# A change to a kernel

A Trainium2 kernel in raw Bass. Each change is traced through the code before it is run; then its result is given, and at the end why.

## The inputs

From the reference program:

~~~python
D_MODEL = 1024
BATCH = 1
SEQ = 512
DEPTH = 2
DEC_BATCH = 8
DEC_SEQ = 1
PAST_LEN = 4096
PAGE_SIZE = 128
N_EVEN = (DEPTH + 1) // 2
N_ODD = DEPTH // 2
CHUNK = 64
CONV_W = 4
EPS = 1e-6
DN_HEADS = 4
DN_DK = 128
DN_DV = 128
DN_QK = DN_HEADS * DN_DK
DN_V = DN_HEADS * DN_DV
DN_CONV_DIM = 2 * DN_QK + DN_V
SSM_HEADS = 8
SSM_P = 64
SSM_INNER = SSM_HEADS * SSM_P
SSM_GROUPS = 2
SSM_N = 128
SSM_CONV_DIM = SSM_INNER + 2 * SSM_GROUPS * SSM_N
MIX_EVEN = DN_V + SSM_INNER
IN_EVEN = DN_CONV_DIM + 2 * DN_HEADS + DN_V + SSM_INNER + SSM_CONV_DIM + SSM_HEADS
GLA_HEADS = 4
GLA_DK = 128
GLA_DV = 256
GLA_K = GLA_HEADS * GLA_DK
GLA_V = GLA_HEADS * GLA_DV
GLA_LR = 16
GLA_NORMALIZER = 16.0
IN_ODD = 2 * GLA_K + 2 * GLA_V + GLA_LR
PEER_HEADS = 8
PEER_DQ = 256
PEER_NKEYS = 128
PEER_TOPK = 16
PEER_N = PEER_NKEYS * PEER_NKEYS
PEER_BLOCK = 256
kernel_name = "hybrid_gdn_ssd_gla_peer_step"
~~~

The reference program's inputs, by name, type and shape:

~~~text
x_prompt: float32 [1, 512, 1024]
x_sample: float32 [8, 1, 1024]
state_dn_conv: float32 [1, 8, 3, 1536]
state_dn: float32 [1, 8, 4, 128, 128]
state_ssm_conv: float32 [1, 8, 3, 1024]
state_ssm: float32 [1, 8, 8, 64, 128]
state_gla: float32 [1, 8, 4, 128, 256]
ln_mix: float32 [2, 1024]
ln_ffn: float32 [2, 1024]
ln_final: float32 [1024]
w_in_even: float32 [1, 1024, 3600]
w_out_even: float32 [1, 1024, 1024]
dn_conv_w: float32 [1, 4, 1536]
dn_a_log: float32 [1, 4]
dn_dt_bias: float32 [1, 4]
dn_norm_w: float32 [1, 128]
ssm_conv_w: float32 [1, 4, 1024]
ssm_conv_b: float32 [1, 1024]
ssm_a_log: float32 [1, 8]
ssm_dt_bias: float32 [1, 8]
ssm_d: float32 [1, 8]
ssm_norm_w: float32 [1, 512]
w_in_odd: float32 [1, 1024, 3088]
gla_w_gate2: float32 [1, 16, 512]
gla_b_gate: float32 [1, 512]
gla_norm_w: float32 [1, 256]
w_out_odd: float32 [1, 1024, 1024]
peer_w_q: float32 [2, 1024, 2048]
peer_keys1: float32 [2, 8, 128, 128]
peer_keys2: float32 [2, 8, 128, 128]
peer_u: float32 [2, 16384, 1024]
peer_v: float32 [2, 16384, 1024]
~~~

## The kernel

This version passes the check below. Parts that the changes do not touch are left out, as marked.

~~~python
import concourse.bass as bass
from concourse import mybir
from contextlib import ExitStack
P = 128
D = 1024
KD = D // P
NP_TOK = 512
NS_TOK = 8
T = 520
EPS = 1e-6
NKEY = 128
TOPK = 16
PH = 8
NEXP = NKEY * NKEY
NPICK = PH * TOPK
RING = 7
SMALL = 8
DIAGS = 4
WSLOTS = 3
STEPS = 139
LEVELS = 7
GC = 32
BIG = 1e30
IDENT, ONES, CAUSAL, STRICT, LEVEL0 = 0, 1, 2, 3, 4
GLAMASK = LEVEL0 + LEVELS
NMASK = GLAMASK + 1
NLOADS = 11
GEMMS = [("even_in", 28), ("even_out", 8), ("query0", 16), ("odd_in", 24), ("odd_out", 8), ("query1", 16)]
BLOCKS = dict(GEMMS)
BASE = {name: sum(b for _, b in GEMMS[:k]) for k, (name, _) in enumerate(GEMMS)}
NBLOCKS = sum(BLOCKS.values())
S = 4
PAIR_AT = (0, 256)
PAIR_N = (256, 264)
MAXN = 264
TILE_AT = (0, 128, 256, 384, 512)
ROWS = (P, P, P, P, NS_TOK)
ORDER = [(name, p) for names in (("even_in", "even_out", "query0"), ("odd_in", "odd_out", "query1"))
         for p in range(2) for name in names]
FIRST_BLOCK = {k: sum(BLOCKS[n] for n, _ in ORDER[:i]) for i, k in enumerate(ORDER)}
UNITS = [(L, t) for L in range(2) for t in range(4)]
CHOICES = [(L, t) for L in range(2) for t in (0, 1, 2, 3, S)]
SAMPLE = (4, 9)
SAMPLE_FROM, SAMPLE_STEP = 72, 7
def picks(t):
    order = []
    for k in range(NPICK):
        i, rest = divmod(k - SAMPLE_FROM, SAMPLE_STEP)
        if t == 3 and rest == 0 and 0 <= i < NS_TOK:
            order.append((S, i))
        order.append((t, k))
    return order
PICKS = [picks(t) for _, t in UNITS]
COUNT = [len(order) for order in PICKS]
FIRST = [sum(COUNT[:u]) for u in range(len(UNITS) + 1)]
SAMPLE_G = [[FIRST[4 * L + 3] + PICKS[3].index((S, i)) for i in range(NS_TOK)] for L in range(2)]
KEPT = ((0, 1, 16), (1, 4, 8), (4, 8, 4), (8, 16, 1))
ROW_AT = [0, 16, 24, 32, 40, 44, 48, 52] + list(range(56, 64))
NCAND = 64
SHARE = {0: "21111111", 1: "11123100", 2: "01221112", 3: "22100000", 4: "01221111", 5: "11222100"}
WHICH = ((), (2,), (1, 3), (1, 2, 3), (0, 1, 2, 3))
ASIDE = [t != S and u in SHARE and 0 < k < NPICK - 1 and k % 4 in WHICH[int(SHARE[u][k // 16])]
         for u in range(len(UNITS)) for t, k in PICKS[u]]
SUMMED = [sum(ASIDE[:g]) for g in range(len(ASIDE) + 1)]
TURNED = [g - n for g, n in enumerate(SUMMED)]
HAS_ASIDE = [any(ASIDE[FIRST[u]:FIRST[u + 1]]) for u in range(len(UNITS))]
HSLOT = (0, 1, 0, 1, 2)
HTOK = [4 * L + (1, 2, 3, 4, 3)[t] for L, t in CHOICES]
ENDS = [SAMPLE_G[L][-1] + 1 if t == S else FIRST[4 * L + t + 1] for L, t in CHOICES]
BEFORE = [[ENDS[v] for v in range(w) if HSLOT[CHOICES[v][1]] == HSLOT[CHOICES[w][1]]][-1:] for w in range(len(CHOICES))]
GROUP = 2
def best_no(u):
    return u + PH // GROUP
def score_no(u, h=PH - 1):
    return h + 1 if u == 0 else PH + u
END = 1 << 30
EVEN_B, ODD_A, ODD_B = 0, 260, 521
RATE = {"even_in": 4, "even_out": 5, "query0": 5, "odd_in": 4, "odd_out": 4, "query1": 5}
LEAD = 2
SPREAD_LEAD = 3
TOPK_AT = [(-1, 1, -1), (0, 3, 127), (195, 3, 255), (256, 4, 383), (298, 6, 440),
           (434, 2, 519), (521, 4, 647), (711, 3, 775), (777, 2, 890), (856, 6, 960)]
def even_slot(p, off):
    return min(EVEN_B + off, FIRST[2] - 1) if p else -1
def odd_slot(p, off):
    return min(ODD_B + off, FIRST[6] - 1) if p else min(ODD_A + off, FIRST[4] - 1)
def topk_slot(u, off):
    at, _, limit = TOPK_AT[u]
    return -1 if u == 0 else min(at + off, limit)
BESIDE = (2, 7)
QUARTER = 20
def part_off(u, q):
    return step_off(u, QUARTER * q) - 2
def step_off(u, i):
    return 5 + i // TOPK_AT[u][1]
AHEAD = 8
IN_ORDER = (list(range(28)), list(range(20, 28)) + list(range(20)))
def done_off(name, j):
    return (KD * j + KD - 1) // RATE[name]
def in_slot(p, i, c=KD - 1, more=0):
    return even_slot(1, E_IN + (KD * (i - AHEAD) + c) // RATE["even_in"] + more) if p and i >= AHEAD else -1
def in_place(p, j):
    return IN_ORDER[p].index(j)
E_IN, E_SCAN, E_SCAN_LEN = 3, 50, 37
E_SAMPLE, E_MIX, E_OUT, E_QUERY = 124, 160, 171, 190
SKEW = 8
O_NORM, O_IN, O_GK, O_SCAN, O_SCAN_LEN = 0, 13, 62, 70, 20
O_SAMPLE = 111
O_MIX, O_OUT, O_QUERY = (112, 153), (122, 163), (144, 185)
L2, SAMPLE_L2, MIX, ODD_MIX = (1, 3), 4, (2, 5), (6, 7)
SQ_L2, SQ_SAMPLE, SQ_MIX, SQ_ODD = (1, 4), 5, (3, 7), (8, 9)
class Strand:
    def __init__(self, work):
        self.work = work
        self.slot = next(work, END)
    def upto(self, now):
        while self.slot <= now:
            self.slot = next(self.work, END)
def build_program(nc, io):
    f32, u32 = mybir.dt.float32, mybir.dt.uint32
    ALU = mybir.AluOpType
    ACT = mybir.ActivationFunctionType
    X = mybir.AxisListType.X
    with ExitStack() as ctx:
        def sb(name, shape, dt=f32):
            return ctx.enter_context(nc.sbuf_tensor(name, shape, dt))
        sems = {}
        def sem(name):
            if name not in sems:
                sems[name] = ctx.enter_context(nc.semaphore(name))
            return sems[name]
        xT = sb("xT", [P, KD, T])
        wring = sb("wring", [P, WSLOTS, KD, P])
        masks = sb("masks", [P, NMASK, P])
        ln = sb("ln", [P, 5, KD])
        iota = sb("iota", [P, TOPK])
        oneh = sb("oneh", [P, NS_TOK * NS_TOK])
        eps = sb("eps", [P, 6])
        conv_w = sb("conv_w", [P, 20, 4])
        conv_b = sb("conv_b", [P, 20])
        small_w = sb("small_w", [P, KD, 16])
        glr_w = sb("glr_w", [P, KD, 16])
        small_b = sb("small_b", [P, 16])
        a_log = sb("a_log", [P, 12])
        head_w = sb("head_w", [P, 16])
        gate2 = sb("gate2", [17, 512])
        pack = sb("pack", [P, 176])
        ps = ctx.enter_context(nc.psum_tensor("ps", [P, 8, 512], f32))
        ident = masks[:, IDENT, :]
        ones = masks[:, ONES, :]
        causal = masks[:, CAUSAL, :]
        def mask4(k):
            return masks[:, k:k + 1, :].to_broadcast([P, 4, P])
        def bank4(bank):
            return ps[:, bank, :].rearrange("p (h i) -> p h i", h=4)
        ring = sb("ring", [P, RING, 2 * D])
        htok = sb("htok", [P, 3, D])
        otok = sb("otok", [P, D])
        diag = sb("diag", [P, DIAGS, P])
        picked = sb("picked", [P, 2, NPICK], u32)
        gates = sb("gates", [P, 2, NPICK])
        ids = sb("ids", [P, 2, NPICK])
        tail_gate = sb("tail_gate", [P, NS_TOK])
        tail_pick = sb("tail_pick", [P, NS_TOK], u32)
        pre = sb("pre", [P, SMALL])
        act_v = sb("act_v", [P, SMALL])
        gated = sb("gated", [P, SMALL])
        hT = sb("hT", [P, KD, MAXN])
        state = sb("state", [P, 1024])
        s_dn = state[:, 0:512].rearrange("p (h c) -> p h c", h=4)
        s_ssm = state[:, 512:1024]
        s_gla = state[:, :].rearrange("p (h c) -> p h c", h=4)
        KEEP = 8912
        keep = sb("keep", [P, KEEP])
        SCRATCH = 11400
        scratch = sb("scratch", [P, SCRATCH])
        class Region:
            def __init__(self, of, size, at=0):
                self.of, self.at, self.end = of, at, size
            def take(self, *shape, dt=f32):
                n = 1
                for x in shape:
                    n *= x
                v = self.of[:, self.at:self.at + n]
                self.at += n
                assert self.at <= self.end, (self.at, self.end)
                if dt != f32:
                    v = v.bitcast(dt)
                if len(shape) == 2:
                    v = v.rearrange("p (a b) -> p a b", a=shape[0])
                if len(shape) == 3:
                    v = v.rearrange("p (a b c) -> p a b c", a=shape[0], b=shape[1])
                return v
        ev = Region(keep, KEEP)
        conv = ev.take(20, MAXN)
        gz = ev.take(8, MAXN)
        hist = ev.take(20, 3)
        tail_c = ev.take(3, 20)
        g_raw = ev.take(5, 16)
        g_abs = ev.take(5, 16)
        g_sp = ev.take(5, 16)
        g12 = ev.take(5, 12)
        beta = ev.take(5, 4)
        neg_a = ev.take(12)
        norm_at = ev.at
        stage = ev.take(2, MAXN + 3)
        ends = ev.take(20, 3 + NS_TOK)
        x_new = ends[:, :, 3:3 + NS_TOK]
        root_rows = ev.take(MAXN)
        sample_sq = stage[:, 0, 0:8 * NS_TOK].rearrange("p (h b) -> p h b", h=8)
        def scan_temps(sc):
            return [sc.take(12, P), sc.take(12, P)] + [sc.take(4, P) for _ in range(11)] + \
                [sc.take(4, 512), sc.take(2, P), sc.take(12), sc.take(12), sc.take(12), sc.take(4), sc.take(8)]
        temps = (scan_temps(Region(scratch, SCRATCH)),
                 scan_temps(Region(ring[:, :, :].rearrange("p r d -> p (r d)"), RING * 2 * D)))
        SCAN_BANKS = ((0, 1, 2, 3, 7), (4, 5, 6, 7, 3), (2, 3, 4, 5, 6))
        cv = Region(scratch, SCRATCH)
        buf_c = cv.take(3, 20, NS_TOK)
        new_c = cv.take(3, 20, NS_TOK)
        acc_c = cv.take(20, NS_TOK)
        tmp_c = cv.take(20, NS_TOK)
        sq_qk = Region(scratch, SCRATCH, cv.at).take(8, 256)
        sq8 = Region(scratch, SCRATCH, 9000).take(8, MAXN)
        sm = Region(scratch, 9000)
        sm_dn = sm.take(32, P)
        sm_ssm = sm.take(NS_TOK, 512)
        sm_r = sm.take(4, NS_TOK)
        sm_xd = sm.take(4, NS_TOK)
        sm_val = sm.take(24)
        sm_diag = sm.take(NS_TOK, 24)
        sm_bc = sm.take(NS_TOK, 24)
        od = Region(keep, KEEP)
        oproj = od.take(24, MAXN)
        glrT = od.take(MAXN)
        gk = od.take(2, 512)
        assert od.at <= norm_at
        nm = Region(keep, KEEP, norm_at)
        nsq = nm.take(2, MAXN)
        nacc = nm.take(MAXN)
        nrt = nm.take(MAXN)
        early = Region(htok[:, 2, :], D)
        early_sq = early.take(2, MAXN)
        early_acc = early.take(MAXN)
        early_rt = early_sq[:, 0, :]
        def norm_tiles(k, p):
            return (early_sq, early_acc, early_rt) if (k, p) == (0, 1) else (nsq, nacc, nrt)
        ok = Region(scratch, SCRATCH)
        (bt, dm, dl, e_q, e_k, e_b, kc, ko, gatt, qt, kt, qb) = [ok.take(4, P) for _ in range(12)]
        vtok = ok.take(8, P)
        gk2 = ok.take(2, 512)
        sm_a = ok.take(4, NS_TOK)
        sm_a2 = ok.take(4, NS_TOK)
        sm_q = ok.take(4, NS_TOK)
        states = [s_gla] + [ok.take(4, 256) for _ in range(3)] + [s_gla]
        og = Region(scratch, SCRATCH)
        sm_gla = [og.take(8, 256) for _ in range(2)]
        o_sq = og.take(8, MAXN)
        assert og.at <= 8192
        tk = Region(scratch, SCRATCH)
        query = tk.take(2 * PH, MAXN)
        keys = tk.take(2 * PH, NKEY)
        score = tk.take(2 * PH, NKEY)
        eq = score.rearrange("p a b -> p (a b)").rearrange("p (h c) -> p h c", h=PH)
        cand_at = tk.at
        cand = tk.take(PH, NCAND)
        late = Region(scratch, cand_at + PH * TOPK * TOPK, tk.at)
        tk.at = late.end
        posu = late.take(PH, TOPK, dt=u32)
        posf = late.take(PH, TOPK)
        diff = late.take(PH, TOPK)
        ssum = late.take(PH)
        first_of = late.take(PH, TOPK)
        row_of = late.take(PH, TOPK)
        topv = tk.take(2 * PH, TOPK)
        topi = tk.take(2 * PH, TOPK, dt=u32)
        topf = tk.take(2 * PH, TOPK)
        bests = tk.take(PH, TOPK)
        bestj = tk.take(PH, TOPK, dt=u32)
        zq = Region(scratch, tk.at, cand_at).take(2 * PH, P)
        zq_own = scratch[:, cand_at:cand_at + 2 * PH * (P + NS_TOK)]\
            .rearrange("p (k c) -> p k c", c=P + NS_TOK)[:, :, 0:NS_TOK]
        sk = Region(scratch, cand_at, cand_at - 2 * PH * NKEY)
# ... lines 283 to 302 left out
        FINAL = ((0, 256, 6, 784), (256, 128, 7, 908))
# ... lines 304 to 310 left out
        ROWS_AT = FIRST[7] + 20
        LAST_NO = 10
        def norm_no(k, p):
            return 8 + p if k == 4 else 4 * (k // 2) + 2 * p + k % 2
        def sum_no(k, p):
            return p if k == 0 else 2 if (k, p) == (1, 0) else norm_no(k, p)
        def squares_no(k, p):
            return sum_no(k, p) - 1
        def norm_cols(k, p):
            return FINAL[p][0:2] if k == 4 else (PAIR_AT[p], PAIR_N[p])
        def norm_slot(k, p):
            if k == 4:
                return lambda off: FINAL[p][3] + off
            if k < 2:
                return lambda off: even_slot(p, E_OUT + off) if k else -1
            base = O_NORM if k == 2 else O_OUT[p]
            return lambda off: odd_slot(p, base + off)
        def square_off(k, c):
            return c if k % 2 == 0 else done_off(("even_out", "odd_out")[k // 2], c) + 1
        def even_scan(n):
            return lambda off: even_slot(1, E_SCAN + E_SCAN_LEN * (n % 2) + off) if n > 1 else off
        def side_by_side(scan):
            first, second = Strand(scan(0)), Strand(scan(1))
            for v in range(E_SCAN_LEN + SKEW + 1):
                first.upto(v)
                second.upto(v - SKEW)
        def odd_scan(n):
            return lambda off: odd_slot(n // 2, O_SCAN + O_SCAN_LEN * (n % 2) + off)
# ... lines 339 to 345 left out
            def params():
                n = 0
                for dst, src in ((conv_w[:, :, :], io["conv_w"]), (conv_b[:, :], io["conv_b"]),
                                 (small_w[:, :, :], io["small_w"]), (small_b[:, :], io["small_b"].to_broadcast([P, 16])),
                                 (a_log[:, :], io["a_log"].to_broadcast([P, 12])), (masks[:, 2:, :], io["masks"][:, 2:, :]),
                                 (xT[:, :, 256:T], io["xT"][:, :, 256:T]), (glr_w[:, :, :], io["glr_w"]),
                                 (head_w[:, :], io["head_w"]), (gate2[:, :], io["gate2"]), (pack[:, :], io["pack"])):
                    sp.dma_start(dst, src).then_inc(sem("params"), 16)
                    n += 1
                assert n == NLOADS
# ... lines 356 to 372 left out
        def _(pool):
            LAG = RING
            def even(p):
                def at(off):
                    return even_slot(p, off + LAG)
# ... lines 378 to 421 left out
                def at(off):
                    return odd_slot(p, off + LAG)
# ... lines 424 to 445 left out
            def mixers():
                for layer in (even, odd):
                    for p in range(2):
                        yield from layer(p)
                for p in range(2):
                    yield norm_slot(4, p)(20 + LAG)
                    pool.wait_ge(sem("h_ready"), norm_no(4, p) + 1)
                    c0, n = norm_cols(4, p)
                    pool.dma_start(io["o_y"][:, :, c0:c0 + n], y_out[p]).then_inc(sem("y_stored"), 16)
# ... lines 455 to 481 left out
            pool.wait_ge(sem("gla_stored"), 16)
            pool.wait_ge(sem("gla_chunk_stored0"), 32)
            pool.wait_ge(sem("gla_chunk_stored1"), 32)
            pool.wait_ge(sem("y_stored"), 16 * 3)
        @block.tensor
        def _(pe):
            def mm(out, lhsT, rhs, start=True, stop=True):
                return pe.matmul(out, lhsT, rhs, start=start, stop=stop)
            def norm(k, p):
                n = norm_cols(k, p)[1]
                yield norm_slot(k, p)(square_off(k, KD - 1) + 1)
                pe.wait_ge(sem("squares_added"), (squares_no(k, p) + 1) * KD)
                mm(ps[:, 2, 0:n], ones, nacc[:, 0:n]).then_inc(sem("ssq_ready"), 1)
            def first_norm():
                pe.wait_ge(sem("base_loaded"), 32)
                for c in (0, 1, 2, 3, 5):
                    if c in (0, 2):
                        pe.wait_ge(sem("first_squares"), c // 2 + 1)
                    elif c in (1, 3):
                        pe.wait_ge(sem("other_squares"), c // 2 + 1)
                    else:
                        pe.wait_ge(sem("other_squares"), 3)
                    last = mm(ps[:, 2, 0:256], ones, first_sq[:, c, :], c == 0, c == 5)
                last.then_inc(sem("ssq_ready"), 1)
            def early_sum():
                pe.wait_ge(sem("squares_added"), (squares_no(0, 1) + 1) * KD)
                mm(ps[:, 6, 0:MAXN], ones, early_acc).then_inc(sem("ssq_ready"), 1)
            def first_rows():
                pe.wait_ge(sem("score_ready"), score_no(0))
                for t in range(2):
                    for c in range(KD):
                        last = pe.transpose(ps[:, 4 + 2 * t + c // 4, (c % 4) * P:(c % 4 + 1) * P],
                                            hT[:, c, t * P:(t + 1) * P], ident)
                    last.then_inc(sem("htok_mm"), 1)
            def first_scores(h):
                pe.wait_ge(sem("keys_loaded"), 16)
                pe.wait_ge(sem("gemm_free"), FIRST_BLOCK["query0", 0] + 2 * h + 2)
                if h >= 4:
                    pe.wait_ge(sem("score_ready"), score_no(0, h - 4))
                for k in (2 * h, 2 * h + 1):
                    last = mm(ps[:, 4 + h % 4, (k % 2) * P:(k % 2 + 1) * P], query[:, k, 0:P], keys[:, k, :])
                last.then_inc(sem("score_mm"), 1)
            def head_sums(out, squares, heads, first=True, final=True):
                for i, h in enumerate(heads):
                    last = mm(out, oneh[:, NS_TOK * h:NS_TOK * h + NS_TOK], squares(i),
                              first and i == 0, final and i == len(heads) - 1)
                if final:
                    last.then_inc(sem("sums_ready"), 1)
            def head_rows(outs, n):
                for h, out in enumerate(outs):
                    last = mm(out, ident[0:NS_TOK, h:h + 1].to_broadcast([NS_TOK, P]), root_rows[0:NS_TOK, 0:n])
                last.then_inc(sem("rows_ready"), 1)
            def even_gates(p, i):
                if p == 0 and i == 0:
                    pe.wait_ge(sem("params"), 16 * NLOADS)
                if p and i == 0:
                    pe.wait_ge(sem("score_ready"), score_no(1))
                rows = NS_TOK if i == 2 else P
                for c in range(KD):
                    last = mm(ps[0:rows, 4, 16 * i:16 * i + 16], hT[:, c, i * P:i * P + rows], small_w[:, c, :],
                              c == 0, c == KD - 1)
                if i == 1 + p:
                    last.then_inc(sem("gates_mm"), 1)
            def beside_even_in(p, j):
                if j in range(3, 5 + p):
                    even_gates(p, j - 3)
                if j == 14:
                    pe.wait_ge(sem("sq_ready"), SQ_L2[p])
                    head_sums(ps[0:NS_TOK, 5, 0:256], lambda b: sq_qk[:, b, :], range(8))
                if j == 18:
                    pe.wait_ge(sem("gates_read"), p + 1)
                    pe.wait_ge(sem("inverse"), L2[p])
                    head_rows([ps[:, 4 + b // 2, (b % 2) * 256:(b % 2) * 256 + 256] for b in range(8)], 256)
# ... lines 555 to 586 left out
            def scan_even(n):
                slot = even_scan(n)
                q, m = n % 2, n // 2
                A, B, C, E, G = SCAN_BANKS[min(n, 2)]
# ... lines 591 to 593 left out
                def col(b):
                    return conv[:, b, at:at + P]
# ... lines 596 to 701 left out
            ROW_BANK = (2, 3, 6, 7)
            def sample_even():
                def slot(off):
                    return even_slot(1, E_SAMPLE + 4 + off)
# ... lines 706 to 785 left out
            ADDED = ((2, 7), (5, 6))
# ... lines 787 to 812 left out
                def added(c):
                    for h in range(4):
                        last = mm(ps[:, ADDED[c % 2][h // 2], (h % 2) * 256:(h % 2) * 256 + 256],
                                  ko[c * GC:(c + 1) * GC, h, :],
                                  vtok[c * GC:(c + 1) * GC, 2 * h:2 * h + 2, :].rearrange("p a b -> p (a b)"))
                    last.then_inc(sem("added_mm"), 1)
# ... lines 819 to 845 left out
                def slot(off):
                    return odd_slot(1, O_SAMPLE + off + 2)
# ... lines 848 to 905 left out
            def mixers():
                pe.wait_ge(sem("eps_ready"), 1)
                for layer in (even, odd):
                    for p in range(2):
                        yield from layer(p)
                for p in range(2):
                    yield from norm(4, p)
            def last_rows(g):
                if g == ROWS_AT:
                    for c in range(KD):
                        last = pe.transpose(ps[:, 4 + c // 4, (c % 4) * P:(c % 4 + 1) * P],
                                            xT[:, c, TILE_AT[3]:TILE_AT[3] + P], ident)
                    last.then_inc(sem("htok_mm"), 1)
                if g == SAMPLE_G[1][-1] + 5:
                    sample_columns(1)
            def sample_columns(L):
                pe.wait_ge(sem("sample_out"), L + 1)
                for c in range(KD):
                    last = pe.transpose(ps[:, 2, c * NS_TOK:(c + 1) * NS_TOK], htok[0:NS_TOK, 2, c * P:(c + 1) * P],
                                        ident[0:NS_TOK, 0:NS_TOK])
                if L:
                    last.then_inc(sem("out_mm"), 1)
                return last
# ... lines 929 to 979 left out
            def spread(L, b):
                if b == 0:
                    pe.wait_ge(sem("tail_chosen"), L + 1)
                    pe.wait_ge(sem("htok_ready"), HTOK[5] if L == 0 else HTOK[9])
                    pe.wait_ge(sem("root_ready"), norm_no(3, 0) + 1 if L == 0 else norm_no(4, 1) + 1)
                if b >= 2:
                    pe.wait_ge(sem("dotted"), SAMPLE_G[L][b - 2] + 1)
                for h in range(2):
                    last = mm(ps[:, 4 + 2 * (b % 2) + h, :], ident[0:NS_TOK, b:b + 1].to_broadcast([NS_TOK, P]),
                              htok[0:NS_TOK, 2, 512 * h:512 * h + 512])
                last.then_inc(sem("spread"), 1)
# ... lines 991 to 1032 left out
        def _(act):
            def f(out, in_, func, **k):
                return act.activation(out, in_, func, **k)
# ... lines 1036 to 1047 left out
            def first_norm():
                act.wait_ge(sem("eps_ready"), 1)
                f(act_v[:, 0:1], eps[:, 0:1], ACT.Sqrt)
                for c in (0, 2, 4, 6, 7):
                    act.wait_ge(sem(f"x_loaded{c // 4}"), 16)
                    f(first_sq[:, c, :], xT[:, c, 0:256], ACT.Square).then_inc(sem("first_squares"), 1)
                root(0, 0)
                act.wait_ge(sem("params"), 16 * NLOADS)
            def root(k, p):
                n = norm_cols(k, p)[1]
                act.wait_ge(sem("ssq_ready"), sum_no(k, p) + 1)
                f(norm_tiles(k, p)[2][:, 0:n], ps[:, 6 if (k, p) == (0, 1) else 2, 0:n], ACT.Sqrt, scale=1.0 / D, bias=eps[:, 0:1]).then_inc(sem("root_ready"), 1)
            def norm(k, p):
                slot = norm_slot(k, p)
                for c in range(KD):
                    yield slot(square_off(k, c))
                    square(k, p, c)
                yield slot(square_off(k, KD - 1) + 2)
                root(k, p)
            def copy(name, p, j, dst):
                b = FIRST_BLOCK[name, p] + j
                act.wait_ge(sem("gemm_done"), b + 1)
                f(dst, ps[:, 2 + b % 2, 0:PAIR_N[p]], ACT.Copy).then_inc(sem("gemm_free"), 1)
            def first_scores(h):
                act.wait_ge(sem("score_mm"), score_no(0, h))
                f(score[:, 2 * h:2 * h + 2, :].rearrange("p k i -> p (k i)"),
                  ps[:, 4 + h % 4, 0:2 * P], ACT.Copy).then_inc(sem("score_ready"), 1)
            def first_exp(group):
                act.wait_ge(sem("best_diff"), group + 1)
                v = diff[:, group * GROUP:(group + 1) * GROUP]
                f(v, v, ACT.Exp).then_inc(sem("best_exp"), 1)
            def query_copies(L, p, slot, off):
                for j in range(2 * PH):
                    yield slot(p, off + done_off(f"query{L}", j) + 1)
                    if p and j == 0:
                        for name, count in ((("even_stored", 64),), (("gla_chunk_stored0", 32), ("gla_chunk_stored1", 32)))[L]:
                            act.wait_ge(sem(name), count)
                    copy(f"query{L}", p, j, query[:, j, 0:PAIR_N[p]])
                    if L == 0 and p == 0 and j and j % 2 == 0:
                        first_scores(j // 2 - 1)
                if L == 0 and p == 0:
                    first_scores(PH - 1)
                    c0, n = norm_cols(0, 1)
                    act.wait_ge(sem("htok_mm"), 2)
                    for c in range(KD):
                        f(hT[:, c, 0:n], xT[:, c, c0:c0 + n], ACT.Copy, scale=ln[:, 0, c:c + 1]).then_inc(sem("half_scaled"), 1)
                    for t in range(2):
                        f(htok[:, t, :].rearrange("p (b i) -> p b i", b=2), ps[:, 4 + 2 * t:6 + 2 * t, :], ACT.Copy)\
                            .then_inc(sem("htok_ready"), 1)
                    for group in range(PH // GROUP - 1):
                        first_exp(group)
            def roots(count, in_, scale, bias):
                act.wait_ge(sem("sums_ready"), count)
                f(root_rows[0:NS_TOK, 0:in_.shape[1]], in_, ACT.Sqrt, scale=scale, bias=bias).then_inc(sem("roots_ready"), 1)
            R8 = slice(0, NS_TOK)
            def gates_even(p):
                r = slice(2 * p, 2 * p + 2 + p)
                act.wait_ge(sem("gates_abs"), p + 1)
                f(g_abs[:, r], g_abs[:, r], ACT.Exp, scale=-1.0).then_inc(sem("gates_exp"), 1)
                if p == 0:
                    f(neg_a, a_log[:, :], ACT.Exp)
                act.wait_ge(sem("gates_exp"), p + 1)
                f(g_abs[:, r], g_abs[:, r], ACT.Ln, bias=eps[:, 2:3])
                f(beta[:, r], g_raw[:, r, 12:16], ACT.Sigmoid).then_inc(sem("gates_act"), 1)
            def scan_even(n):
                slot = even_scan(n)
                q, m = n % 2, n // 2
                A, B, C, E, G = SCAN_BANKS[min(n, 2)]
                (dec, erow, nmat, qkt, kbt, kout, vb, pmat, xmat, vt, qi, xd, xo, nl, btk, eend, gct, egc, b_e, d_end) = temps[n == 1]
                kb, wt, vn = vt, vt, xmat
                yield slot(5)
                act.wait_ge(sem(f"dec_ready{q}"), m + 1)
                f(dec, dec, ACT.Exp)
                f(egc, gct, ACT.Exp)
                f(erow, ps[:, A:A + 3, :].rearrange("p b (h i) -> p (b h) i", h=4), ACT.Exp).then_inc(sem(f"erow_ready{q}"), 1)
                for l in range(1, LEVELS):
                    yield slot(12 + 3 * (l - 1))
                    act.wait_ge(sem(f"vt_mm{q}"), 6 * m + l)
                    f(vt, bank4(A), ACT.Copy).then_inc(sem(f"vt_ready{q}"), 1)
                yield slot(29)
                act.wait_ge(sem(f"end_mm{q}"), 4 * m + 1)
                f(wt, bank4(E), ACT.Copy, scale=-1.0).then_inc(sem(f"end_copied{q}"), 1)
                yield slot(30)
                act.wait_ge(sem(f"end_mm{q}"), 4 * m + 2)
                f(vn, bank4(A), ACT.Copy).then_inc(sem(f"end_copied{q}"), 1)
            def conv_silu(p, i):
                act.wait_ge(sem("conv_done"), 20 * p + 4 * i + 4)
                x = conv[:, 4 * i:4 * i + 4, 0:256]
                f(x, x, ACT.Silu).then_inc(sem("conv_silu"), 1)
            def even(p):
                n = PAIR_N[p]
                if p == 0:
                    first_norm()
                for i, j in enumerate(IN_ORDER[p]):
                    yield in_slot(p, i, more=1)
                    b = FIRST_BLOCK["even_in", p] + i
                    if j < 20:
                        if 20 * p + j >= 2:
                            act.wait_ge(sem("conv_done"), 20 * p + j - 1)
                        act.wait_ge(sem("gemm_done"), b + 1)
                        f(conv[:, j, 0:256], ps[:, 2 + b % 2, 0:256], ACT.Identity, scale=conv_w[:, j, 3:4], bias=conv_b[:, j:j + 1])
                        if p:
                            f(ends[:, j, :], ps[:, 2 + b % 2, 253:264], ACT.Copy)
                        else:
                            f(hist[:, j, :], ps[:, 2 + b % 2, 253:256], ACT.Copy)
                        copy("even_in", p, i, stage[:, j % 2, 3:3 + n])
                    else:
                        if p == 0:
                            square(0, 1, j - 20)
                        act.wait_ge(sem("gemm_done"), b + 1)
                        f(gz[:, j - 20, 0:n], ps[:, 2 + b % 2, 0:n], ACT.Copy if p else ACT.Silu).then_inc(sem("gemm_free"), 1)
                        if p and j == 24:
                            first_exp(PH // GROUP - 1)
                    if j % 4 == 1 and 4 < j < 20:
                        conv_silu(p, j // 4 - 1)
                    if j == 8:
                        gates_even(p)
                    if j == 10:
                        act.wait_ge(sem("conv_silu"), 5 * p + 2)
                        if p:
                            act.wait_ge(sem("score_mm"), score_no(1))
                        f(sq_qk, conv[:, 0:8, 0:256], ACT.Square).then_inc(sem("sq_ready"), 1)
                    if j == 14:
                        roots(L2[p], ps[R8, 5, 0:256], eps[R8, 3:4], eps[R8, 4:5])
                    if j == 21 and p == 0:
                        conv_silu(p, 4)
                if p == 0:
                    root(0, 1)
                else:
                    yield in_slot(p, 27, more=3)
                    conv_silu(p, 4)
                    f(gz[:, :, 0:n], gz[:, :, 0:n], ACT.Silu).then_inc(sem("gz_ready"), 1)
                    yield in_slot(p, 27, more=4)
                if p:
                    act.wait_ge(sem("conv_done"), 41)
                    x = conv[:, :, 256:264]
                    f(x, x, ACT.Silu).then_inc(sem("conv_silu"), 1)
                if p:
                    act.wait_ge(sem("conv_silu"), 11)
                    f(sample_sq, conv[:, 0:8, 256:264], ACT.Square).then_inc(sem("sq_ready"), 1)
                    yield even_slot(p, E_SCAN + 2)
                    roots(SAMPLE_L2, ps[R8, 7, 0:NS_TOK], eps[R8, 3:4], eps[R8, 4:5])
                if p == 0:
                    side_by_side(scan_even)
                else:
                    for i in range(2):
                        yield from scan_even(2 * p + i)
                if p:
                    yield even_slot(1, E_SAMPLE)
                    act.wait_ge(sem("even_group"), 5)
                    f(sm_val[0:NS_TOK, 0:12], g12[0:NS_TOK, 4, :], ACT.Exp).then_inc(sem("sm_exp"), 1)
                yield even_slot(p, E_MIX)
                act.wait_ge(sem("mixed"), p + 1)
                f(sq8[:, 0:4, 0:n], hT[:, 0:4, 0:n], ACT.Square).then_inc(sem("sq_ready"), 1)
                yield even_slot(p, E_MIX + 1)
                act.wait_ge(sem("ssm_gated"), p + 1)
                f(sq8[:, 4:8, 0:n], hT[:, 4:8, 0:n], ACT.Square).then_inc(sem("sq_ready"), 1)
                yield even_slot(p, E_MIX + 4)
                roots(MIX[p], ps[R8, 4, 0:n], eps[R8, 5:6], eps[R8, 0:1])
                yield from norm(1, p)
                yield from query_copies(0, p, even_slot, E_QUERY)
            def scan_odd(n):
                slot = odd_scan(n)
                yield slot(2)
                act.wait_ge(sem("dm_ready"), n + 1)
                f(e_q, dm, ACT.Exp)
                f(e_k, dm, ACT.Exp, scale=-1.0)
                f(e_b, bt, ACT.Exp)
                f(dl, dl, ACT.Exp).then_inc(sem("exps_ready"), 1)
                yield slot(6)
                act.wait_ge(sem("v_mm"), n + 1)
                f(vtok, ps[:, 3:5, :].rearrange("p b (v i) -> p (b v) i", v=4), ACT.Copy).then_inc(sem("vtok_ready"), 1)
            def odd(p):
                n = PAIR_N[p]
                yield from norm(2, p)
                for j in range(24):
                    yield odd_slot(p, O_IN + done_off("odd_in", j) + 1)
                    copy("odd_in", p, j, oproj[:, j, 0:n])
                yield odd_slot(p, O_GK + 1)
                act.wait_ge(sem("glr_mm"), p + 1)
                act.wait_ge(sem("glr_ones"), p + 1)
                f(glrT[0:16, 0:n], ps[0:16, 4, 0:n], ACT.Copy).then_inc(sem("glr_ready"), 1)
                yield odd_slot(p, O_GK + 4)
                act.wait_ge(sem("gk_abs"), p + 1)
                f(gk2, gk2, ACT.Exp, scale=-1.0).then_inc(sem("act_gk"), 1)
                if p:
                    f(sm_a2, sm_a2, ACT.Exp, scale=-1.0).then_inc(sem("act_gk"), 1)
                act.wait_ge(sem("act_gk"), (1, 4)[p])
                f(gk2, gk2, ACT.Ln, bias=eps[:, 2:3]).then_inc(sem("act_gk"), 1)
                if p:
                    f(sm_a2, sm_a2, ACT.Ln, bias=eps[:, 2:3]).then_inc(sem("act_gk"), 1)
                    yield odd_slot(p, O_GK + 5)
                    act.wait_ge(sem("sm_gk"), 1)
                    f(sm_a, sm_a, ACT.Exp, scale=1.0 / 16).then_inc(sem("sm_alpha"), 1)
                for i in range(2):
                    yield from scan_odd(2 * p + i)
                    if i == 0:
                        yield odd_scan(2 * p)(8)
                        act.wait_ge(sem("gemm_free"), FIRST_BLOCK["odd_in", p] + 24)
                        f(oproj[:, 16:24, 0:n], oproj[:, 16:24, 0:n], ACT.Silu).then_inc(sem("gz_ready"), 1)
                yield odd_slot(p, O_MIX[p])
                act.wait_ge(sem("mixed"), 3 + p)
                if p:
                    act.wait_ge(sem("gla_chunk_stored0"), 32)
                    act.wait_ge(sem("gla_chunk_stored1"), 32)
                f(o_sq[:, :, 0:n], hT[:, :, 0:n], ACT.Square).then_inc(sem("sq_ready"), 1)
                yield odd_slot(p, O_MIX[p] + 2)
                roots(ODD_MIX[p], ps[R8, 4, 0:n], 1.0 / 256, eps[R8, 0:1])
                yield from norm(3, p)
                yield from query_copies(1, p, odd_slot, O_QUERY[p])
            def mixers():
                for layer in (even, odd):
                    for p in range(2):
                        yield from layer(p)
                for p in range(2):
                    yield from norm(4, p)
            def choice():
                for u, (L, t) in enumerate(CHOICES):
                    rows = ROWS[t]
                    if t == S:
                        yield topk_slot(u, 0)
                        act.wait_ge(sem("zeroed"), L + 1)
                        f(zq_own, query[:, :, 256:264], ACT.Copy).then_inc(sem("padded"), 1)
                    for q in range(3 if u in BESIDE else 0):
                        yield topk_slot(u, part_off(u, q) + 1)
                        act.wait_ge(sem("chosen"), u)
                        act.wait_ge(sem("part_mm"), 3 * BESIDE.index(u) + q + 1)
                        f(score[:, 4 * q:4 * q + 4, :].rearrange("p k i -> p (k i)"), ps[:, 4 + q, :], ACT.Copy)\
                            .then_inc(sem("part_ready"), 1)
                    yield topk_slot(u, part_off(u, 3) + 1 if u in BESIDE else 4)
                    if u:
                        act.wait_ge(sem("score_mm"), score_no(u))
                        act.wait_ge(sem("chosen"), u)
                    if t == S:
                        f(s_score, ps[:, 4, 0:NKEY], ACT.Copy).then_inc(sem("score_ready"), 1)
                    elif u in BESIDE:
                        f(score[:, 12:16, :].rearrange("p k i -> p (k i)"), ps[:, 7, :], ACT.Copy).then_inc(sem("score_ready"), 1)
                    elif u:
                        f(score.rearrange("p (b k) i -> p b (k i)", b=4), ps[:, 4:8, :], ACT.Copy).then_inc(sem("score_ready"), 1)
                    if t != S and u > 1:
                        yield topk_slot(u, part_off(u, 3) + 3 if u in BESIDE else 6)
                        act.wait_ge(sem("htok_mm"), HTOK[u])
                        for v in BEFORE[u]:
                            act.wait_ge(sem("dotted"), v)
                        last = f(htok[:, HSLOT[t], :].rearrange("p (b i) -> p b i", b=2), ps[:, 4:6, :], ACT.Copy)
                        if t == 2:
                            for v in BEFORE[SAMPLE[L]]:
                                act.wait_ge(sem("dotted"), v)
                            last = f(htok[0:NS_TOK, HSLOT[S], :].rearrange("p (b i) -> p b i", b=2), ps[0:NS_TOK, 6:8, :], ACT.Copy)
                        last.then_inc(sem("htok_ready"), 1)
                    if u == 0:
                        continue
                    yield topk_slot(u, 10 if t == S else step_off(u, 122))
                    act.wait_ge(sem("best_diff"), best_no(u))
                    v = s_diff[R64] if t == S else diff
                    f(v, v, ACT.Exp).then_inc(sem("best_exp"), 1)
            front, choose = Strand(mixers()), Strand(choice())
            front.upto(-1)
            choose.upto(-1)
            for u, (L, unit) in enumerate(UNITS):
                for j, (t, k) in enumerate(PICKS[u]):
                    g = FIRST[u] + j
                    s = g % SMALL
                    act.wait_ge(sem("dotted"), g + 1)
                    f(act_v[:, s:s + 1], pre[:, s:s + 1], ACT.Gelu_apprx_tanh).then_inc(sem("gelu_done"), 1)
                    act.wait_ge(sem("gelu_done"), g + 1)
                    gate = tail_gate[:, k:k + 1] if t == S else gates[:, HSLOT[t], k:k + 1]
                    f(gated[:, s:s + 1], act_v[:, s:s + 1], ACT.Copy, scale=gate).then_inc(sem("gated"), 1)
                    if not ASIDE[g]:
                        act.wait_ge(sem("gated"), g + 1)
                        d = TURNED[g]
                        if d >= DIAGS:
                            act.wait_ge(sem("v_done"), d - DIAGS + 1)
                        if t == S:
                            dst, src = diag[:, d % DIAGS, 0:NS_TOK], oneh[:, k * NS_TOK:(k + 1) * NS_TOK]
                        else:
                            dst, src = diag[:, d % DIAGS, :], ident
                        f(dst, src, ACT.Copy, scale=gated[:, s:s + 1]).then_inc(sem("weighed"), 1)
                    front.upto(g)
                    choose.upto(g)
                    if g == SAMPLE_G[L][-1] + 3:
                        act.wait_ge(sem("v_done"), TURNED[SAMPLE_G[L][-1] + 1])
                        f(htok[0:NS_TOK, 2, :].rearrange("p (b i) -> p b i", b=2), ps[0:NS_TOK, 2:4, :], ACT.Copy)\
                            .then_inc(sem("sample_out"), 1)
                    if g == ROWS_AT + 2:
                        act.wait_ge(sem("htok_mm"), max(HTOK) + 1)
                        f(last_y.rearrange("p (b i) -> p b i", b=2), ps[:, 4:6, :], ACT.Copy).then_inc(sem("htok_ready"), 1)
                if HAS_ASIDE[u] or u == len(UNITS) - 1:
                    continue
                act.wait_ge(sem("v_done"), TURNED[FIRST[u + 1]])
                act.wait_ge(sem("out_mm"), u)
                f(otok.rearrange("p (b i) -> p b i", b=2), ps[:, 0:2, :], ACT.Copy).then_inc(sem("otok_ready"), 1)
            front.upto(END - 1)
            act.wait_ge(sem("added"), len(UNITS))
            f(s_sq, x_s, ACT.Square).then_inc(sem("squares_ready"), 1)
            act.wait_ge(sem("ssq_ready"), LAST_NO + 1)
            f(s_root, ps[:, 3, 0:NS_TOK], ACT.Sqrt, scale=1.0 / D, bias=eps[:, 0:1]).then_inc(sem("root_ready"), 1)
            act.wait_ge(sem("squares_added"), KD * (squares_no(4, 1) + 1) + 1)
            f(row_sum[:, 2:3], row_sum[:, 2:3], ACT.Sqrt, scale=1.0 / D, bias=eps[:, 0:1]).then_inc(sem("root_ready"), 1)
        @block.vector
        def _(dve):
            tt, stt, tsc, cp = dve.tensor_tensor, dve.scalar_tensor_tensor, dve.tensor_scalar, dve.tensor_copy
            SUB, ADD, MUL = ALU.subtract, ALU.add, ALU.mult
            scale = float(P) ** -0.5
            def signal(name):
                dve.drain()
                dve.sem_inc(sem(name), 1)
            def bc(v, n):
                return v.rearrange("p (k a) -> p k a", a=1).to_broadcast([P, v.shape[1], n])
            def at_end(v):
                return v[:, :, P - 1:P]
            def add_square(k, p, c):
                n = norm_cols(k, p)[1]
                dve.drain()
                dve.wait_ge(sem("squares_ready"), squares_no(k, p) * KD + c + 1)
                sq, acc, _ = norm_tiles(k, p)
                if c == 0:
                    cp(acc[:, 0:n], sq[:, 0, 0:n]).then_inc(sem("squares_added"), 1)
                else:
                    tt(acc[:, 0:n], acc[:, 0:n], sq[:, c % 2, 0:n], ADD).then_inc(sem("squares_added"), 1)
            def first_norm():
                for c in (1, 3, 5):
                    dve.wait_ge(sem(f"x_loaded{c // 4}"), 16)
                    last = tt(first_sq[:, c, :], xT[:, c, 0:256], xT[:, c, 0:256], MUL)
                    if c < 5:
                        last.then_inc(sem("other_squares"), 1)
                for i, c in enumerate((4, 6, 7)):
                    dve.drain()
                    dve.wait_ge(sem("first_squares"), 3 + i)
                    last = tt(first_sq[:, 5, :], first_sq[:, 5, :], first_sq[:, c, :], ADD)
                last.then_inc(sem("other_squares"), 1)
                dve.wait_ge(sem("base_loaded"), 32)
                yield from scale_rows(0, 0)
                dve.wait_ge(sem("params"), 16 * NLOADS)
            def scale_rows(k, p):
                c0, n = norm_cols(k, p)
                slot = norm_slot(k, p)
                off = square_off(k, KD - 1) + 3
                yield slot(off)
                dve.wait_ge(sem("root_ready"), sum_no(k, p) + 1)
                if k == 2:
                    dve.wait_ge(sem("htok_mm"), (4, 6)[p])
                dve.reciprocal(nrt[:, 0:n], nrt[:, 0:n])
                dve.drain()
                out = y_out[p] if k == 4 else hT
                for c in range(KD):
                    if c == 4:
                        yield slot(off + 1)
                    last = stt(out[:, c, 0:n], xT[:, c, c0:c0 + n], ln[:, k, c:c + 1], nrt[:, 0:n], MUL, MUL)
                    if (k, p) == (0, 0) and c < KD - 1:
                        last.then_inc(sem("first_scaled"), 1)
                last.then_inc(sem("h_ready"), 1)
            def norm(k, p):
                slot = norm_slot(k, p)
                for c in range(KD):
                    yield slot(square_off(k, c) + 1)
                    add_square(k, p, c)
                yield from scale_rows(k, p)
            def residual(name, p, k):
                c0, n = PAIR_AT[p], PAIR_N[p]
                slot = norm_slot(k, p)
                for j in range(KD):
                    yield slot(done_off(name, j) + 1)
                    b = FIRST_BLOCK[name, p] + j
                    dve.wait_ge(sem("gemm_done"), b + 1)
                    x = xT[:, j, c0:c0 + n]
                    tt(x, ps[:, 2 + b % 2, 0:n], x, ADD).then_inc(sem("gemm_free"), 1)
                    if j:
                        add_square(k, p, j - 1)
                yield slot(done_off(name, KD - 1) + 2)
                add_square(k, p, KD - 1)
                yield from scale_rows(k, p)
            def conv_block(p, j):
                b = FIRST_BLOCK["even_in", p] + in_place(p, j)
                dve.wait_ge(sem("gemm_free"), b + 1)
                x = stage[:, j % 2, :]
                y = conv[:, j, 0:256]
                if p:
                    cp(x[:, 0:3], hist[:, j, :])
                for s in range(1, 4):
                    if s > 1 or p:
                        dve.drain()
                    last = stt(y, x[:, 3 - s:259 - s], conv_w[:, j, 3 - s:4 - s], y, MUL, ADD)
                last.then_inc(sem("conv_done"), 1)
            def conv_sample():
                def wcol(k):
                    return conv_w[:, :, k:k + 1].to_broadcast([P, 20, NS_TOK])
                dve.wait_ge(sem("buf_loaded"), 16)
                dve.wait_ge(sem("score_mm"), score_no(1))
                tt(acc_c, x_new, wcol(3), MUL)
                cp(tail_c.rearrange("p k n -> p n k"), ends[:, :, 0:3])
                for k in range(3):
                    tt(tmp_c, buf_c[:, k], wcol(k), MUL)
                    dve.drain()
                    tt(acc_c, acc_c, tmp_c, ADD)
                    cp(new_c[:, k], x_new if k == 2 else buf_c[:, k + 1])
                    dve.drain()
                tt(conv[:, :, 256:264], acc_c, conv_b[:, :].rearrange("p (n a) -> p n a", a=1).to_broadcast([P, 20, NS_TOK]), ADD)
                signal("conv_done")
            def inverse(count, n):
                dve.wait_ge(sem("roots_ready"), count)
                r = root_rows[0:NS_TOK, 0:n]
                dve.reciprocal(r, r).then_inc(sem("inverse"), 1)
            def l2_scale(p):
                dve.wait_ge(sem("rows_ready"), L2[p])
                for b in range(0, 8, 4):
                    x = conv[:, b:b + 4, 0:256]
                    tt(x, x, ps[:, 4 + b // 2:6 + b // 2, :].rearrange("p a (c i) -> p (a c) i", c=2), MUL)
                signal("l2_done")
# ... lines 1457 to 1469 left out
            def gates_even_end(p):
                count = 2 + p
                r = slice(2 * p, 2 * p + count)
                dve.wait_ge(sem("gates_act"), p + 1)
                tt(g_sp[:, r], g_sp[:, r], g_abs[:, r], ADD)
                if p == 0:
                    tsc(neg_a, neg_a, -1.0, None, MUL)
                dve.drain()
                tt(g12[:, r], g_sp[:, r, 0:12], neg_a.rearrange("p (a c) -> p a c", a=1).to_broadcast([P, count, 12]), MUL)
                signal("g_ready")
            def scan_even(n):
                slot = even_scan(n)
                q, m = n % 2, n // 2
                A, B, C, E, G = SCAN_BANKS[min(n, 2)]
# ... lines 1484 to 1487 left out
                def cols(a, b):
                    return conv[:, a:b, at:at + P]
# ... lines 1490 to 1569 left out
            ROW_BANK = (2, 3, 6, 7)
            def sample_even():
                def slot(off):
                    return even_slot(1, E_SAMPLE + 4 + off)
                S_ = slice(256, 264)
# ... lines 1575 to 1731 left out
            def chunks(v):
                return v.rearrange("p h (c i) -> p (h c) i", i=GC)
            ADDED = ((2, 7), (5, 6))
# ... lines 1735 to 1777 left out
                def slot(off):
                    return odd_slot(1, O_SAMPLE + off + 2)
# ... lines 1780 to 1819 left out
            def odd(p):
                yield from norm(2, p)
                dve.memset(glrT[0:17, :], 1.0)
                signal("glr_ones")
                yield from gates_odd(p)
                for i in range(2):
                    yield from scan_odd(2 * p + i)
                if p:
                    yield from sample_odd()
                yield from mix_odd(p)
                yield from residual("odd_out", p, 3)
# ... lines 1831 to 1848 left out
            def kept_sums(R, H):
                rows, heads = R.stop, H.stop - H.start
                v = topv[R, 2 * H.start:2 * H.stop].rearrange("p (h s) a -> p h s a", s=2)
                for a, b, n in KEPT:
                    at = ROW_AT[a]
                    tt(cand[R, H, at:at + (b - a) * n].rearrange("p h (a b) -> p h a b", b=n),
                       v[:, :, 0, a:b].rearrange("p h (a b) -> p h a b", b=1).to_broadcast([rows, heads, b - a, n]),
                       v[:, :, 1:2, 0:n].to_broadcast([rows, heads, b - a, n]), ADD)
# ... lines 1857 to 1863 left out
                def each(v):
                    return v[R].rearrange("p (k a) -> p k a", k=1)
# ... lines 1866 to 1890 left out
            def topk_step(u, i):
                L, t = CHOICES[u]
                rows = ROWS[t]
                R = slice(0, rows)
# ... lines 1895 to 2066 left out
            def join_out(u):
                dve.wait_ge(sem("v_done"), TURNED[FIRST[u + 1]])
                dve.wait_ge(sem("side_done"), SUMMED[FIRST[u + 1]])
                x = otok.rearrange("p (b i) -> p b i", b=2)
                tt(x, x, ps[:, 0:2, :], ADD).then_inc(sem("otok_ready"), 1)
            def add_out(u):
                dve.wait_ge(sem("out_mm"), u + 1)
                t = UNITS[u][1]
                x = xT[:, :, TILE_AT[t]:TILE_AT[t] + P]
                last = tt(x, x, ps[:, 0:2, :].rearrange("p b (c i) -> p (b c) i", c=4), ADD)
                if t == 3:
                    last = add_sample()
                last.then_inc(sem("added"), 1)
            def add_sample():
                return tt(x_s, x_s, ps[:, 2, 0:KD * NS_TOK].rearrange("p (c b) -> p c b", c=KD), ADD)
# ... lines 2082 to 2139 left out
INPUTS = dict(
# ... lines 2141 to 2146 left out
OUTPUTS = dict(
    o_y=(P, KD, T), o_yt=(P, D), o_conv_p=(P, 3, 20), o_conv_s=(P, 3, 20, NS_TOK), o_dn=(P, 9, 512), o_ssm=(P, 9, 512),
    o_gla=(P, 9, 1024))
def constant_masks():
    import numpy as np
    r, c = np.arange(P)[:, None], np.arange(P)[None, :]
    m = [r == c, r == r + 0 * c, c >= r, c > r]
    for l in range(LEVELS):
        s = 1 << l
        m.append((r // (2 * s) == c // (2 * s)) & (r // s < c // s))
    m.append((r // GC == c // GC) & (c >= r))
    return np.ascontiguousarray(np.stack(m, axis=1).astype(np.float32))
def packing():
    import numpy as np
    r = np.arange(P)[:, None]
    c = np.arange(64)[None, :]
    sides = [(r // 8 == 2 * (c // 8) + side) & (r % 8 == c % 8) for side in range(2)]
    j = np.arange(8)[None, :]
    row_at = np.tile(np.array(ROW_AT), (P, 1))
    return np.ascontiguousarray(np.concatenate(sides + [r // 8 == j, r % 8 == j, row_at, NKEY * row_at], axis=1)
                                .astype(np.float32))
def kernel(**inp):
# ... lines 2169 to 2171 left out
    A = {k: np.asarray(v) for k, v in inp.items()}
    f = np.ascontiguousarray
    def rows(w):
        return w.reshape(KD, P, -1).transpose(1, 0, 2)
    def blocks(w):
        return w.reshape(KD, P, -1, P).transpose(2, 1, 0, 3).reshape(-1, P, D)
    def cols(v):
        return v.reshape(-1, P).T
# ... lines 2180 to 2218 left out
    io = {k: nc.dram_tensor("in_" + k, s, f32, kind="ExternalInput").ap() for k, s in INPUTS.items()}
    for k, s in INPUTS.items():
        assert ins[k].shape == s and ins[k].dtype == np.float32, (k, ins[k].shape, s)
    io.update({k: nc.dram_tensor("out_" + k, s, f32, kind="ExternalOutput").ap() for k, s in OUTPUTS.items()})
# ... lines 2223 to 2237 left out
~~~

## The check

Each version is built for the chip and then run in the instruction-level simulator with its race detector on. The run must end, and the outputs must be finite and agree with the reference within bounds. A version can fail by a data race, a semaphore race, a deadlock, NaN or inf, wrong values, a read of memory that it has not written, or a refusal by the build. The simulator fills memory that was never written with NaN and refuses most reads of bytes that still belong to an earlier tile.

## Change 1, to the kernel above

~~~diff
--- before.py
+++ after.py
@@ -57,7 +57,7 @@
 KEPT = ((0, 1, 16), (1, 4, 8), (4, 8, 4), (8, 16, 1))
 ROW_AT = [0, 16, 24, 32, 40, 44, 48, 52] + list(range(56, 64))
 NCAND = 64
-SHARE = {0: "21111111", 1: "11123100", 2: "01221112", 3: "22100000", 4: "01221111", 5: "11222100"}
+SHARE = {0: "21001111", 1: "13123100", 2: "00122111", 3: "22210000", 4: "01221111", 5: "11222100"}
 WHICH = ((), (2,), (1, 3), (1, 2, 3), (0, 1, 2, 3))
 ASIDE = [t != S and u in SHARE and 0 < k < NPICK - 1 and k % 4 in WHICH[int(SHARE[u][k // 16])]
          for u in range(len(UNITS)) for t, k in PICKS[u]]
@@ -74,12 +74,12 @@
 def score_no(u, h=PH - 1):
     return h + 1 if u == 0 else PH + u
 END = 1 << 30
-EVEN_B, ODD_A, ODD_B = 0, 260, 521
+EVEN_B, ODD_A, ODD_B = 0, 276, 521
 RATE = {"even_in": 4, "even_out": 5, "query0": 5, "odd_in": 4, "odd_out": 4, "query1": 5}
 LEAD = 2
 SPREAD_LEAD = 3
 TOPK_AT = [(-1, 1, -1), (0, 3, 127), (195, 3, 255), (256, 4, 383), (298, 6, 440),
-           (434, 2, 519), (521, 4, 647), (711, 3, 775), (777, 2, 890), (856, 6, 960)]
+           (450, 3, 519), (521, 4, 647), (711, 3, 775), (777, 2, 890), (856, 6, 960)]
 def even_slot(p, off):
     return min(EVEN_B + off, FIRST[2] - 1) if p else -1
 def odd_slot(p, off):
~~~

### Trace

1. Hunks, in order.
 - `SHARE`: new digit strings for units 0 to 3. It alters `ASIDE`, `SUMMED` and `TURNED`, hence the counts on `v_done`, `side_done` and `weighed`, and the `diag` slot.
 - `ODD_A` 260 to 276: every `odd_slot(0, off)` moves 16 later. It touches `hT`, `oproj`, scratch and banks 2 and 3.
 - `TOPK_AT[5]` (434, 2, 519) to (450, 3, 519): the top-k of choice 5, (1, 0). It touches banks 4 to 7, `score`, `htok` slot 0, `score_mm`, `htok_mm` and `htok_ready`.

2. `SHARE`. Each string keeps eight digits, none above 4, so `WHICH[int(...)]` stays in range. Units 0 to 3 each keep a nonzero digit, so `HAS_ASIDE` is unchanged. Each printed wait takes its number from `TURNED` or `SUMMED`: `d = TURNED[g]`, `TURNED[SAMPLE_G[L][-1] + 1]`, `TURNED[FIRST[u + 1]]` and `SUMMED[FIRST[u + 1]]`. For unit 0, k=32 to 63 now has digit 0, so no pick there is aside and all go through `diag`; the wait `v_done >= d - DIAGS + 1` still guards slot reuse. The printed consumers follow the same lists. The side-sum code is left out.

3. Slot base. Each of units 3 and 7 has 8 extra sample picks, so `COUNT` = 128, 128, 128, 136, 128, 128, 128, 136 and `FIRST` = 0, 128, 256, 384, 520, 648, 776, 904, 1040. `odd_slot(0, off)` is min(276+off, 519).

4. Does layer 1's first pair finish its queries before choice 5 reads them? `O_QUERY[0]` is 144. The last copy has `done_off("query1", 15)` = 127//5 = 25, so its slot is 276+144+26 = 446. Choice 5 copies scores at `topk_slot(5, 4)` = 454. The order holds, and both moved by 16.

5. Does choice 5 end in time? The last step, 138, has offset 5+138//3 = 51, slot 501, below 519 and before unit 4 starts at 520. It fits.

6. Do gemm banks 2 and 3 meet the sample accumulation? Sample pick i of layer 0 sits at 384+72+8i, that is 456, 464, ... 512, and ACT reads `ps[0:NS_TOK, 2:4, :]` at 515. The last query copy is at 446. ACT issues the first sample `weighed` only after that, so this stays clear by ten slots.

7. Does the scaling at k=2 still get its `htok_mm`? `scale_rows(2, 0)` runs near 276+10 = 286 and needs 4. Choice 3, at 256, gives that count by about 262. No trouble.

8. Now the sample spread, which also uses banks 4 to 7. For b = 0 and L = 0, `spread` does `pe.wait_ge(sem("htok_ready"), HTOK[5] if L == 0 else HTOK[9])`. `HTOK[5]` = 4+1 = 5. Which increment is the fifth? Two come from `query_copies(0, 0)`, the third from choice 2, the fourth from choice 3, none from choice 4 (`t == S`), and the fifth from choice 5. Only ACT's `last.then_inc(sem("htok_ready"), 1)` for choice 5 can satisfy it; the later ones follow it on the same queue.

9. When does ACT issue it? After `yield topk_slot(u, part_off(u, 3) + 3 if u in BESIDE else 6)`: 5 is not in `BESIDE`, so the slot is min(450+6, 519) = 456. Formerly it was 440. `Strand.upto(now)` proceeds while `slot <= now`, so `choose.upto(455)` leaves it pending and `choose.upto(456)` runs it.

10. What precedes that on ACT in trip g = 456? The trip opens with `act.wait_ge(sem("dotted"), g + 1)`, so `dotted` >= 457, and only afterwards calls `choose.upto(g)`. Pick 456 is exactly sample pick 0, `SAMPLE_G[0][0]`.

11. What does that dot need? `spread` broadcasts row b of the sample's `htok` over all partitions and increments `spread`; for b >= 2 it waits `dotted >= SAMPLE_G[L][b - 2] + 1` before rewriting the bank. So sample dot 0 consumes `spread(0, 0)`. The VectorE line that does this is left out, but the bank reuse wait shows the reader.

12. Closing the loop: ACT at 456 waits for dot 456; dot 456 waits for `spread` 1; PE's spread waits for `htok_ready` 5; that increment lies behind ACT's wait. ACT is strict FIFO, so it cannot overtake. With slot 440 the copy came 16 picks earlier, before any sample pick. Nothing timing-dependent enters.

13. Other slots: `spread` for layer 0 also needs `root_ready` 6, from `root(3, 0)` at 276+122+16+2 = 416, which comes in time. The layer 1 spread waits on choices from 777 onward, untouched.

14. Ranking: the `SHARE` recount, the queries and the banks close. The four-way wait at pick 456 is certain on every schedule, by one slot. The forecast is that the engines stop there.

Verdict before the run: it deadlocks (chance of passing: 5 in 100).

### Result

The version deadlocked.

~~~text
DeadlockException: Deadlock detected!
simulate(): machine quiescent with 7 timeline(s) still parked — deadlock:
  Core 0: ACT waits for DVE, DVE waits for PE, PE waits for ACT.
  Core 0: ACT is stuck at I-15041 (Activation, kernel.py:1035): dotted (Sem228) is 456 and must be >= 457. DVE I-22662 (TensorScalarPtr, kernel.py:2126) would add 1, but comes 1 instruction after I-22661, where DVE is stuck; 583 more instructions would add to it.
  Core 0: DVE is stuck at I-22661 (EventSemaphore, just before kernel.py:2126): spread (Sem227) is 0 and must be >= 1. PE I-8810 (Matmult, kernel.py:489) would add 1, but comes 2 instructions after I-8808, where PE is stuck; 15 more instructions would add to it.
  Core 0: PE is stuck at I-8808 (EventSemaphore, just before kernel.py:489): htok_ready (Sem191) is 4 and must be >= 5. ACT I-15049 (Activation, kernel.py:1035) would add 1, but comes 5 instructions after I-15041, where ACT is stuck; 4 more instructions would add to it.
  Core 0: SP is stuck at I-375 (DMACopy, kernel.py:364): gemm_done (Sem107) is 152 and must be >= 153. PE I-9143 (Matmult, kernel.py:489) would add 1, but comes 239 instructions after I-8808, where PE is stuck; 47 more instructions would add to it.
  Core 0: PL is stuck at I-2418 (RegisterMove, just before kernel.py:473): v_done (Sem128) is 321 and must be >= 322. PE I-8813 (Matmult, kernel.py:489) would add 1, but comes 4 instructions after I-8808, where PE is stuck; 515 more instructions would add to it.
~~~

## Trying a fix

Steps 8 to 12 found it. The message matches: ACT at `dotted` 456 of 457, DVE at `spread` 0 of 1, PE at `htok_ready` 4 of 5. `v_done` 321 places PE before pick 453's product. The new `TOPK_AT[5]` start is the fault; choice 5 must finish its row copy sooner.

~~~diff
--- before.py
+++ after.py
@@ -80,5 +80,5 @@
 SPREAD_LEAD = 3
 TOPK_AT = [(-1, 1, -1), (0, 3, 127), (195, 3, 255), (256, 4, 383), (298, 6, 440),
-           (450, 3, 519), (521, 4, 647), (711, 3, 775), (777, 2, 890), (856, 6, 960)]
+           (446, 3, 519), (521, 4, 647), (711, 3, 775), (777, 2, 890), (856, 6, 960)]
 def even_slot(p, off):
     return min(EVEN_B + off, FIRST[2] - 1) if p else -1
~~~

Choice 5's score copy moves to slot 450 and its row copy to 452. Both follow the last query copy at 446 and precede 453, where PE stopped for the spread. Step 138 falls at 497, below 519. The risk is in PE's left-out slots: its transposes must precede the spread, and its scores must follow the last query product, likely at 445. Starting at 446 probably satisfies both. Chance of passing: 82 in 100.

The patched version passed the check.

The run confirms that a start of 446 breaks the ring with the new `SHARE`, `ODD_A` 276 and rate 3 kept; the patched version was not run on a chip. The patch cures the fault and adds no wait. It gives up four slots of choice 5's delay: the score copy now trails the last query copy by 4 slots, not 8. The forecast guessed PE's left-out transpose and score slots, and the pass does not show their numbers.

## Why change 1 failed

The deciding rule is that a wait on an in-order engine cannot end when every increment that could complete it depends, directly or through other engines, on work that stands behind the wait on that same engine. The Trainium skill states that the ScalarE queue is strict FIFO, so a chip would hang too. The passing kernel has the same three waits; there slot 434+6 = 440 put choice 5's row copy 16 picks before the first sample dot.

The trace in hindsight. The forecast was right, and steps 8 to 12 decided it. Step 13 is false where it says "The layer 1 spread waits on choices from 777 onward". `HTOK[9]` is 7, and the seventh `htok_ready` comes from choice 7, at slot 711+26 = 737; its conclusion, untouched, stands. Step 14's "four-way wait" is three-way: ACT, DVE, PE. Step 11 inferred the dot's wait on `spread` because that line is left out; the message prints it. Step 2 left side-sum code unread; the patched version keeps all the new `SHARE` strings and passed. Step 1's bank list for `ODD_A` is too short: `scan_odd` reads `ps[:, 3:5, :]` and `ADDED` names banks 5 to 7, so the moved work also uses banks 4 to 7, which no step checked against choices 3 and 4. The patched version keeps 276 and ran without a report there.

To carry over. When a slot constant moves work on an in-order engine, check for each increment in that work whether its consumer also feeds, directly or through other engines, a wait that the same engine issues earlier; here the copy had to come before pick 456.
